# A change to a kernel

A Trainium2 kernel in raw Bass. Each change is traced through the code before it is run; then its result is given, and at the end why.

## The inputs

From the reference program:

~~~python
D_MODEL = 1024
BATCH = 1
SEQ = 256
DEPTH = 2
GRID_W = 64
CTX_LEN = 256
HEAD_DIM = 64
ROPE_BASE = 10000.0
NORM_EPS = 1e-6
NEG_INF = -1e30
Q_BLOCK = 128
DIFF_HEADS = 4
DIFF_WIDTH = DIFF_HEADS * 2 * HEAD_DIM
NA_HEADS = 8
NA_WIDTH = NA_HEADS * HEAD_DIM
NA_MAX_ROWS = 8
NA_COLS = 16
AB_Q_COLS = DIFF_WIDTH + NA_WIDTH
AB_IN = 3 * DIFF_WIDTH + 3 * NA_WIDTH
AB_OUT = DIFF_WIDTH + NA_WIDTH
GQA_HEADS = 16
GQA_KV_HEADS = 4
GQA_GROUP = GQA_HEADS // GQA_KV_HEADS
SWA_WINDOW = 128
C_Q_COLS = GQA_HEADS * HEAD_DIM
C_KV_COLS = GQA_KV_HEADS * HEAD_DIM
C_IN = C_Q_COLS + 2 * C_KV_COLS
FFN_HIDDEN = (8 * D_MODEL + 3 * 256 - 1) // (3 * 256) * 256
N_EVEN = (DEPTH + 1) // 2
N_ODD = DEPTH // 2
DEPTH_2 = 4
N_MIXERS = 3
MEM_LEN = 256
BLOCK = 128
ROPE_THETA = 10000.0
NEG = -1e30
LN_EPS = 1e-5
RMS_EPS = 1e-6
A_HEADS = 16
A_KV_HEADS = 4
A_HEAD_DIM = 64
A_WINDOW = 128
LRU_WIDTH = D_MODEL
LRU_BLOCKS = 4
LRU_BLOCK_W = LRU_WIDTH // LRU_BLOCKS
LRU_CONV = 4
LRU_C = 8.0
def setup_inputs(seed=0):
    out = dict(first_inputs(seed))
    for name, value in second_inputs(seed + 1).items():
        if name != "x":
            out[name + "_2"] = value
    return out
def setup_inputs(seed=0):
    import zlib
    import numpy as np
    out = dict(_drawn_inputs(seed))
    spreads = {}
    factors = {'norm_g': 8.0,
     'diff_lambda': 8.0,
     'diff_sub_g': 8.0,
     'na_rpb': 8.0,
     'attn_sinks': 8.0,
     'final_g': 5.481,
     'a_sinks_2': 7.629,
     'b_conv_b_2': 8.0,
     'b_b_rgate_2': 38.513,
     'b_b_igate_2': 8.0,
     'c_q_norm_2': 8.0,
     'c_kv_norm_2': 8.0,
     'f_conv_b_2': 8.0}
    for name, (base, spread) in spreads.items():
        noise = np.random.default_rng([zlib.crc32(name.encode()), seed]).standard_normal(out[name].shape)
        drawn = base * np.exp(spread * noise) if base else spread * noise
        out[name] = jnp.asarray(drawn.astype(out[name].dtype))
    for name, factor in factors.items():
        out[name] = (out[name] * factor).astype(out[name].dtype)
    return out
~~~

## The kernel

This version passes the check below. Parts that the changes do not touch are left out, as marked.

~~~python
import math
from contextlib import ExitStack
import numpy as np
import concourse.bass as bass
from concourse import mybir
P = 128
T = 256
D = 1024
# ... lines 9 to 16 stand in the diff
LOOPS = (FT - 2) // BODY - 1
PEELED = range(2 + BODY * LOOPS, FT)
N_COND = P + 4 * (KD - 1)
EPS_RMS = 1e-6
EPS_LN = 1e-5
FAR = 1e30
HD = 64
ALPHA = (2.0 * 4) ** 0.25
# ... lines 25 to 46 left out
    at, n = {}, 0
    for name, size in sizes:
        at[name] = n
# ... lines 50 to 54 left out
def constants():
# ... lines 56 to 70 left out
    out[:, CONSTS["ident"]:][:, :P] = np.eye(P, dtype=np.float32)
# ... lines 72 to 79 left out
    out[:, CONSTS["na"]:][:, :384] = np.where((kc >= start) & (kc < start + 16), 0.0, FAR)
    return out
def unit_bases():
    stages = [("ada0a", 16), ("ab", 32 - 8), ("ada0b", 48), ("ab_out", 8), ("ffn_x0", 66), ("ffn_c0", 66),
              ("c_in", 12), ("ada1", 32), ("c_out", 8), ("ffn_x1", 66), ("mem", 16)]
    for l in range(LAYERS2):
        kind = l % 3
        stages += [[(f"a{l}", 12), (f"a{l}_out", 8)],
# ... lines 88 to 94 stand in the diff
        n += size
    return at, n
UNITS, N_UNITS = unit_bases()
COLS, N_COLS = column_layout()
class Ledger:
    def __init__(self):
        self.at = {}
    def begin(self, semaphores):
# ... lines 103 to 105 left out
    def mark(self, semaphore, *event):
        name = self.name_of[id(semaphore)]
        self.count[name] += 1
        self.at[event] = (name, self.count[name])
        return semaphore, 1
    def when(self, *event):
        if event not in self.at:
            if self.final:
                raise KeyError(event)
            return next(iter(self.semaphores.values())), 1
        name, value = self.at[event]
        return self.semaphores[name], value
def write_program(nc, ins, out, ledger):
# ... lines 119 to 123 left out
    mark, when = ledger.mark, ledger.when
    with ExitStack() as ctx:
        def sb(name, cols, dt=fp32):
            return ctx.enter_context(nc.sbuf_tensor(name, [P, cols], dt))
        xt = sb("xt", 8 * 2 * T)
        high = sb("high", 8 * 2 * T, fp32r)
        low = sb("low", 8 * 2 * T, fp32r)
        qt = sb("qt", 8 * 2 * T)
        kt = sb("kt", 8 * 2 * T)
# ... lines 133 to 142 stand in the diff
        consts = sb("consts", N_CONSTS)
        mods = sb("mods", 2 * 96)
        gains = sb("gains", 2 * 2 * 2 * KD)
        cond = sb("cond_silu", 2 * KD)
        cond4 = sb("cond4", N_COND, fp32r)
        ada_rows = sb("ada_rows", 512)
        ada_cols = sb("ada_cols", 16)
        small = sb("small", 96)
        soft = sb("soft", 112)
        neg_sinks = sb("neg_sinks", 48)
        ones = sb("ones", P)
        mean_of = sb("mean_of", P)
        rstd = sb("rstd", 2 * T)
        var = sb("var", 2 * T)
        sums = qt[:, 0:2 * T]
        banks = [ctx.enter_context(nc.psum_tensor(f"bank{b}", [P, 512], fp32)) for b in range(8)]
# ... lines 159 to 162 left out
        loaded = [sem(f"unit_loaded_{s}") for s in range(RING)]
        unit_high = sem("unit_high")
        unit_ready = sem("unit_ready")
        unit_used = sem("unit_used")
# ... lines 167 to 172 left out
        stats_ready = sem("stats_ready")
# ... lines 174 to 179 left out
        y_ready = sem("y_ready")
        act_done = sem("act_done")
        dve_done = sem("dve_done")
# ... lines 183 to 192 left out
        def X(k, s, n=T):
            return xt[:, 2 * T * k + T * s:2 * T * k + T * s + n]
# ... lines 195 to 212 left out
        def const(name, n, at=0):
            return consts[:, CONSTS[name] + at:CONSTS[name] + at + n]
        def sq(k):
            return scr[:, T * k:T * (k + 1)]
# ... lines 217 to 383 left out
        def ffn_base(name):
            return FT * FFNS.index(name)
        def conv_index(name):
            return FFNS.index(name) - 3
        with nc.Block() as block:
            @block.sync
            def _(sp):
                sp.dma_start(cols[:, :], ins["cols"]).then_inc(columns_loaded, 16)
                stream = ins["units"]
                for u in range(RING):
                    sp.dma_start(whole(ring, u), stream[u]).then_inc(loaded[u], 16)
# ... lines 395 to 405 stand in the diff
                    sp.dma_start(out[k], X(k, 0)).then_inc(stored, 16)
                sp.wait_ge(stored, 16 * KD)
            @block.tensor
            def _(pe):
                reader = {}
                state = {"owed": 0}
                def claim(b):
                    if b in reader:
                        pe.wait_ge(*when(*reader.pop(b)))
                def wait_unit(u):
                    pe.wait_ge(unit_ready, u + 1)
                def release(mm):
                    if state["owed"]:
                        mm.then_inc(unit_used, 1)
                        state["owed"] -= 1
                def product(out, w, x, start, stop, **more):
                    first = pe.matmul(out, w[0], x[0], start=start, stop=False, **more)
                    pe.matmul(out, w[0], x[1], start=False, stop=False, **more)
                    return first, pe.matmul(out, w[1], x[0], start=False, stop=stop, **more)
                def wait_high(u):
                    pe.wait_ge(unit_high, u + 1)
                def product_high(out, w, x, start):
                    first = pe.matmul(out, w[0], x[0], start=start, stop=False)
# ... lines 429 to 432 left out
                def project(st, u0, n_tiles, src, n, depth=KD, ready=None, base=0, per_unit=1, after=None):
                    width = P * per_unit
                    opened = 0
                    if ready and per_unit == 1:
                        opened = min(3, n_tiles)
                        for k in range(depth):
                            pe.wait_ge(*when(*ready(k)))
                            for m in range(opened):
                                if k == 0:
                                    wait_unit(u0 + m)
# ... lines 443 to 517 left out
                def rotate(st, m, slot=0):
# ... lines 519 to 521 left out
                    pe.matmul(banks[b][:, 0:T], const("swap", P), turned(slot + m), start=True, stop=True
                              ).then_inc(*mark(rot_ready, st, "rot", m))
                    reader[b] = (st, "rope", m)
                def stats(st, tiles=KD):
                    for k in range(tiles):
                        if k == 0:
                            claim(7)
                        pe.wait_ge(*when(st, "sq", k))
                        mm = pe.matmul(banks[7][:, T:2 * T], ones[:, :], sq(k), start=(k == 0),
                                       stop=(k == tiles - 1), skip_group_check=True)
                    mm.then_inc(*mark(stats_ready, st, "stats"))
                    reader[7] = (st, "statsread")
                def by_token(x, at, first=False, last=False):
                    for i in range(2):
                        mm = pe.matmul(banks[6][:, at + i:at + i + 1], x[:, P * i:P * (i + 1)], mean_of[:, 0:1],
                                       start=first and i == 0, stop=last, skip_group_check=True)
                    return mm
                def spread(st):
                    for name, b, at in (("mean", 7, 0), ("scale", 6, 6)):
# ... lines 541 to 558 stand in the diff
                    last = KD - 1
                    def after(m):
                        if m < last:
                            return
                        pe.wait_ge(*when(st, "sqsum"))
                        by_token(sums[:, 0:T], 0, first=True)
                        by_token(sums[:, T:2 * T], 2)
                        pe.wait_ge(*when(st, "z", last))
                        by_token(src(last), 0, last=True)
                        pe.wait_ge(*when(st, "sq", last))
                        by_token(sq(last), 2, last=True).then_inc(*mark(stats_ready, st, "stats"))
                        reader[5] = (st, "sqsum")
                        reader[6] = (st, "statsread")
                        spread(st)
                    return after
                def stats_both(st, part=range(KD)):
                    for k in part:
                        if k == 0:
                            claim(7)
                        pe.wait_ge(*when(st, "sq", k))
                        mm = pe.matmul(banks[7][:, :], ones[:, :], sq2(k), start=(k == 0), stop=(k == KD - 1))
                    if k == KD - 1:
                        mm.then_inc(*mark(stats_ready, st, "stats"))
                        reader[7] = (st, "statsread")
                def stats_summed(st, n=T):
                    squares = banks[7][:, 2 * T - n:2 * T]
                    last = KD - 1
                    def after(m):
# ... lines 587 to 589 left out
                        pe.wait_ge(*when(st, "sqsum"))
                        pe.matmul(squares, ones[:, :], sums[:, 2 * T - n:2 * T], start=True, stop=False,
                                  skip_group_check=True)
                        pe.wait_ge(*when(st, "sq", last))
                        pe.matmul(squares, ones[:, :], (sq if n == T else sq2)(last), start=False, stop=True,
                                  skip_group_check=True).then_inc(*mark(stats_ready, st, "stats"))
# ... lines 596 to 598 left out
                def attention(st, items, needs, ada=None):
                    shallow = ada is not None
                    ahead = 1 if shallow else 2
                    last = len(items) - 1
# ... lines 603 to 673 left out
                                                  o_sb(s, width * i + P * o, P), const("ident", P))
# ... lines 675 to 709 left out
                def ffn(name, src, ready):
                    u0, base = UNITS[name], ffn_base(name)
# ... lines 712 to 718 left out
                    def gate_up(r, t, halves=(0, 1)):
                        if t >= 2:
                            pe.wait_ge(hid_ready, r * BODY + (base + t - 1))
                        for half in halves:
                            u = gate_unit(t) + half
                            out = banks[4 + t % 2][:, T * half:T * (half + 1)]
                            pe.wait_ge(unit_high, r * (3 * BODY) + (u + 1))
                            for k in range(KD):
                                one = product_high(out, unit(u, k * P, P), src(k), k == 0)
                                if k == 0:
                                    one.then_inc(unit_used, 1)
                            pe.wait_ge(unit_ready, r * (3 * BODY) + (u + 1))
# ... lines 731 to 733 left out
                    def down(r, t, first=False, last=False):
                        u = down_unit(t)
                        pe.wait_ge(unit_ready, r * (3 * BODY) + (u + 1))
                        pe.wait_ge(hid_ready, r * BODY + (base + t + 1))
                        for mo in range(KD):
                            one, mm = product(banks[mo // 2][:, T * (mo % 2):T * (mo % 2) + T], unit(u, P * mo, P),
                                              hid_split(t), first and mo % 2 == 0, last, skip_group_check=True)
                            if mo == 0:
                                one.then_inc(unit_used, 1)
# ... lines 743 to 745 left out
                    for k in range(KD):
                        pe.wait_ge(*when(*ready(k)))
                        for m in range(3):
                            if k == 0:
                                wait_unit(u0 + m)
                            one, mm = product(banks[4 + m // 2][:, T * (m % 2):T * (m % 2) + T], unit(u0 + m, k * P, P),
                                              src(k), k == 0 and m != 1, k == KD - 1, skip_group_check=True)
                            if (k == 0 and m == 0) or (k == KD - 1 and m):
                                one.then_inc(unit_used, 1)
# ... lines 755 to 814 left out
                for l in range(LAYERS2):
# ... lines 816 to 853 left out
                    else:
# ... lines 855 to 866 left out
                        for n in range(4):
# ... lines 868 to 877 left out
                            reader[n] = (st, "vout", n)
# ... lines 879 to 882 left out
                    project(st + "o", UNITS[st + "_out"], 8, split(0), T, ready=attended,
                            after=stats_tokens(f"ln{l}0", xin))
                    project(f"x{l}q", UNITS[f"x{l}_q"], 8, split(0), T, ready=lambda k, l=l: (f"ln{l}0", "x", k))
                    mem_needs = [(f"x{l}q", "out", 7)] + ([("mem", "out", 7), ("mem", "vout", 7)] if l == 0 else [])
                    attention(f"x{l}t", mem_items(), mem_needs)
                    project(f"x{l}o", UNITS[f"x{l}_out"], 8, split(0), T,
                            ready=lambda k, l=l: (f"x{l}t", "o", k // 2),
                            after=stats_tokens(f"ln{l}1", xin))
                    ffn(f"f{l}", split(0), lambda k, l=l: (f"ln{l}1", "x", k))
                    stats_ffn(f"ln{l}2", xin)
            @block.scalar
            def _(act):
                act.dma_start(consts[:, :], ins["consts"]).then_inc(consts_loaded, 16)
# ... lines 896 to 904 stand in the diff
                    for m in tiles:
                        feed(u0 + m // per_unit)
                        act.wait_ge(*when(st, "proj", m))
                        d = dst(m)
                        act.activation(d, banks[m % 4][:, 0:d.shape[1]], ACT.Copy, scale=scale
                                       ).then_inc(*mark(act_done, st, "out", m))
                def context_half(st, tiles, dst, u0, scale=1.0):
                    for m in tiles:
                        feed(u0 + m)
                        act.wait_ge(*when(st, "proj", m))
                        act.activation(dst(m)[:, T:2 * T], banks[m % 4][:, T:2 * T], ACT.Copy, scale=scale
                                       ).then_inc(*mark(act_done, st, "half", m))
                def feed_each(u0, n):
                    for m in range(n):
                        feed(u0 + m)
                def high_of(st, event, src, s=0, tiles=KD, at=0):
                    for k in range(tiles):
                        act.wait_ge(*when(st, event, k))
                        act.activation(hi(at + k, s), src(k), ACT.Copy).then_inc(*mark(act_done, st, "high", k))
                def gelu(st, tiles, u0):
                    for i, m in enumerate(tiles):
                        feed(u0 + i)
                        act.wait_ge(*when(st, "proj", i))
                        act.activation(vt[:, 2048 + T * m:2048 + T * (m + 1)], banks[i % 4][:, 0:T],
                                       ACT.Gelu_apprx_tanh).then_inc(*mark(act_done, st, "out", i))
                def ada_rows_out(l, g, u):
                    feed(u + 3)
                    act.wait_ge(*when("ada", l, g))
                    act.activation(ada_rows[0:4, :], banks[7][0:4, :], ACT.Copy).then_inc(*mark(act_done, "ada_rows", l, g))
                def ada_cols_out(l, g):
# ... lines 935 to 937 left out
                    act.activation(ada_cols[:, :], banks[7][:, 0:16], ACT.Copy
                                   ).then_inc(*mark(act_done, "ada_colsread", l, g))
                def squares(st, src, tiles=KD, u0=None):
                    for k in range(tiles):
                        if u0 is not None:
                            feed(u0 + k)
                        act.wait_ge(*when(st, "z", k))
                        act.activation(sq(k), src(k), ACT.Square).then_inc(*mark(act_done, st, "sq", k))
# ... lines 946 to 951 stand in the diff
                    act.activation(var[:, 4:6], var[:, 2:4], ACT.Sqrt, scale=-1.0).then_inc(*mark(act_done, st, "root"))
                def squares_both(st, u0=None):
                    for k in range(KD):
                        if u0 is not None:
                            feed(u0 + k)
                        if st != "n0":
                            act.wait_ge(*when(st + "1", "z", k))
                        act.activation(sq2(k), X2(k), ACT.Square).then_inc(*mark(act_done, st, "sq", k))
                def shifted(st, l, part, s, tiles=range(KD)):
                    for k in tiles:
                        act.wait_ge(*when(st, "t", k))
                        act.activation(hi(k, s), tmp(k), ACT.Identity, bias=mod(l, part, k, s)
                                       ).then_inc(*mark(act_done, st, "high", k))
                def shifted_both(st, l, part):
                    for k in range(KD):
                        for s in range(2):
                            act.wait_ge(*when(f"{st}{s}", "t", k))
                            act.activation(hi(k, s), tmp(k, s), ACT.Identity, bias=mod(l, part, k, s)
                                           ).then_inc(*mark(act_done, f"{st}{s}", "high", k))
                def affine(st, i):
                    for k in range(KD):
                        bias = col("ln_b", KD * i + k)
                        act.wait_ge(*when(st, "t", k))
                        act.activation(hi(k, 0), tmp(k), ACT.Identity, bias=bias
                                       ).then_inc(*mark(act_done, st, "high", k))
                        act.activation(X(k, 0), tmp(k), ACT.Identity, bias=bias
                                       ).then_inc(*mark(act_done, st, "value", k))
                def attention(st, items, ada=None, late=None):
                    shallow = ada is not None
                    ahead = 1 if shallow else 2
                    last = len(items) - 1
                    turn = turn_plan(items, SUB_TURNS if st == "at0" else [])
                    def exps(s, a):
# ... lines 985 to 990 left out
                        for i in range(2):
                            b, at = score_bank(s, a, i, shallow)
                            act.activation(probs(s, a, i, d, shallow), banks[b][:, at:at + d["nk"][i]], ACT.Exp,
                                           bias=one(NB, s, a, i), scale=-1.0, accum_out=one(SM, s, a, i)
                                           ).then_inc(*mark(act_done, st, "exp", s, a, i))
                        sink = d["heads"][a]["sink"]
                        if sink is not None:
                            act.activation(both(ES, s, a), both(NB, s, a), ACT.Exp, bias=cols[:, sink:sink + 1]
                                           ).then_inc(*mark(act_done, st, "es", s, a))
                    def out_pt(s, a):
                        d = items[s]
                        for n, (aa, blocks) in enumerate(fulls(d)):
                            if aa == a and on_scalar(d, n):
                                act.wait_ge(*when(st, "pt", s, n))
                                act.activation(probs_t(n, 0, P * len(blocks)), banks[turn[s, n]][:, 0:P * len(blocks)],
                                               ACT.Copy).then_inc(*mark(act_done, st, "ptout", s, n))
                    def out_high(s):
                        d = items[s]
                        if not d["diff"]:
                            act.wait_ge(*when(st, "ot", s))
                            act.activation(tiles_in(high, d), in_bank(turn[s, "ot"], len(d["tiles"])), ACT.Copy
                                           ).then_inc(*mark(act_done, st, "ohigh", s))
                        else:
# ... lines 1014 to 1018 left out
                            a.then_inc(*mark(act_done, "sub", "ss", m, h))
                    def sub_scale(n):
# ... lines 1021 to 1026 left out
                        a.then_inc(*mark(act_done, "sub", "scaled", n))
                    def sub_high(n):
                        act.wait_ge(*when("sub", "ot", n))
                        act.activation(tiles_in(high, diff_pair(n)), in_bank(turn["sub", n], 2), ACT.Identity,
                                       scale=small[:, 1:2]).then_inc(*mark(act_done, "sub", "high", n))
# ... lines 1032 to 1043 left out
                    for s in range(last + 1):
# ... lines 1045 to 1062 left out
                        if s == 1 and late is not None:
                            feed(late)
                        if st == "at0" and s == SUB_ROOT:
                            act.wait_ge(*when("sub", "var"))
                            act.activation(soft[:, SR:SR + 16], soft[:, SS:SS + 16], ACT.Sqrt
                                           ).then_inc(*mark(act_done, "sub", "root"))
                        if st == "at0" and s in SUB_SCALES:
                            sub_scale(SUB_SCALES.index(s))
                    out_high(last)
                    ada_rest(5 * last + 5)
# ... lines 1073 to 1092 stand in the diff
                                w = COLS["f_conv_w"] + (3 * l + 2) * 2 * FT + FT * half + n
                                bb = COLS["f_conv_b"] + l * 2 * FT + FT * half + n
# ... lines 1095 to 1112 stand in the diff
                        for n in range(2, 2 + BODY):
# ... lines 1114 to 1120 stand in the diff
                act.wait_ge(*when("lam_dots"))
                act.activation(small[:, 2:4], small[:, 4:6], ACT.Exp).then_inc(*mark(act_done, "lam_exp"))
                act.wait_ge(*when("lru_abs"))
                act.activation(sm(LRU_NC, 0, 8), sm(LRU_C, 0, 8), ACT.Exp).then_inc(*mark(act_done, "lru_exp"))
                act.wait_ge(*when("lru_exp1"))
                act.activation(sm(LRU_NC, 0, 8), sm(LRU_C, 0, 8), ACT.Ln).then_inc(*mark(act_done, "lru_ln"))
                for g in range(4):
                    ada_rows_out(0, g, UNITS["ada0a"] + 4 * g)
# ... lines 1129 to 1132 left out
                    if g == 2:
                        root("n0", 2 * T)
                        act.dma_start(nbias[:, :], ins["bias"]).then_inc(bias_loaded, 16)
                shifted_both("n0", 0, 0)
                context_half("ab", range(0, 4), Q2, UNITS["ab"], scale=-HD ** -0.5)
                evacuate("ab", range(4, 8), Q2, UNITS["ab"], scale=-HD ** -0.5)
# ... lines 1139 to 1161 left out
                for k in range(KD):
                    act.activation(hi(k, 0), vt[:, T * k:T * (k + 1)], ACT.Copy).then_inc(*mark(act_done, "mem", "high", k))
# ... lines 1164 to 1169 left out
                for l in range(LAYERS2):
# ... lines 1171 to 1176 left out
                    elif kind == 1:
# ... lines 1178 to 1183 left out
                        for g in range(2):
                            half = HALF_RB if g == 0 else HALF_IB
                            for m in range(8):
# ... lines 1187 to 1189 left out
                                act.activation(dst, banks[m % 4][:, 0:T], ACT.Tanh, scale=0.5, bias=sm(half, m)
                                               ).then_inc(*mark(act_done, st, "gateout", 8 * g + m))
                        u2 = UNITS[st + "_gate2"]
                        for m in range(8):
                            r_t, th = qt[:, T * m:T * (m + 1)], qt[:, 2048 + T * m:2048 + T * (m + 1)]
                            act.wait_ge(*when(st, "gateout", m))
                            act.activation(th, r_t, ACT.Tanh, scale=sm(LRU_NC, m), bias=sm(LRU_NC, m)
                                           ).then_inc(*mark(act_done, st, "th", m))
                        feed(u2)
                        for m in range(8):
                            r_t = qt[:, T * m:T * (m + 1)]
                            act.activation(r_t, r_t, ACT.Exp, scale=sm(LRU_C, m), bias=sm(LRU_C, m)
                                           ).then_inc(*mark(act_done, st, "a", m))
                        feed(u2 + 1)
                        act.wait_ge(*when(st, "1-a2", 7))
                        act.activation(qt[:, 2048:4096], qt[:, 2048:4096], ACT.Sqrt).then_inc(*mark(act_done, st, "mult"))
                        gelu(st + "g2", range(2, 8), u2)
                        high_of(st + "y", "value", lambda m: K1(m))
                    else:
                        st = f"m{l}"
                        spare = lambda m: vt[:, 2048 + T * m:2048 + T * (m + 1)]
                        evacuate(st + "d", range(5), spare, UNITS[st + "_down"])
                        feed(UNITS[st + "_down"] + 5)
                        for name, m0, tiles in (("cq", 0, 3), ("ckv", 3, 2)):
                            if m0:
                                act.wait_ge(*when(st + "cq", "stats"))
                            for k in range(tiles):
                                act.wait_ge(*when(st + "d", "out", m0 + k))
                                act.activation(sq(k), spare(m0 + k), ACT.Square
                                               ).then_inc(*mark(act_done, st + name, "sq", k))
                            root(st + name)
                            high_of(st + name, "t", lambda k: tmp(m0 + k), tiles=tiles, at=m0 + (1 if m0 else 0))
                        evacuate(st + "uq", range(8), Q1, UNITS[st + "_uq"], per_unit=2, scale=-192 ** -0.5)
                        feed_each(UNITS[st + "_uq"] + 4, 2)
                        evacuate(st + "uk", range(8), K1, UNITS[st + "_ukv"], per_unit=4)
                        feed(UNITS[st + "_out"] - 1)
                        attention(st + "t", mla_items())
                    for i in range(2):
                        squares(f"ln{l}{i}", lambda k: X(k, 0), u0=UNITS[st + "_out" if i == 0 else f"x{l}_out"])
                        token_root(f"ln{l}{i}")
                        affine(f"ln{l}{i}", 3 * l + i)
                        if i == 0:
# ... lines 1232 to 1238 stand in the diff
            def _(dve):
                steps_done = [0]
                def link(ins):
                    steps_done[0] += 1
                    ins.then_inc(dve_step, 1)
                    dve.wait_ge(dve_step, steps_done[0])
                def evacuate_v(st, tiles, dst):
                    for n in range(tiles):
# ... lines 1247 to 1249 left out
                def spin(st, m, x, kind, scale=1.0, slot=0, halved=False):
# ... lines 1251 to 1254 left out
                    dve.scalar_tensor_tensor(out=turned(slot + m), in0=b, scalar=-scale, in1=const("sin" + kind, T),
                                             op0=ALU.mult, op1=ALU.mult)
                    dve.scalar_tensor_tensor(out=x, in0=b, scalar=scale, in1=const("cos" + kind, T),
                                             op0=ALU.mult, op1=ALU.mult).then_inc(*mark(dve_done, st, "out", m))
                def rope(st, m, x):
                    dve.wait_ge(*when(st, "rot", m))
                    dve.tensor_tensor(x, banks[4 + m % 2][:, 0:T], x, ALU.add).then_inc(*mark(dve_done, st, "rope", m))
# ... lines 1262 to 1269 left out
                def gather(st, k, mean=False, n=T):
# ... lines 1271 to 1275 left out
                    for name, x, held, final in parts:
                        dve.wait_ge(*when(st, "sq" if name == "sqsum" else "z", k))
                        if k:
                            dve.wait_ge(*when(st, name + "_part", k - 1))
# ... lines 1280 to 1283 left out
                        i.then_inc(*mark(dve_done, st, name if k == KD - 2 else name + "_part", k))
                        if k == KD - 2:
                            ledger.at[(st, name)] = ledger.at[(st, name, k)]
                def norm(st, dim, eps):
                    dve.wait_ge(*when(st, "stats"))
                    dve.tensor_scalar(var[:, 0:T], banks[7][:, T:2 * T], 1.0 / dim, eps, ALU.mult, ALU.add
                                      ).then_inc(*mark(dve_done, st, "var"))
                    ledger.at[(st, "statsread")] = ledger.at[(st, "var")]
                    dve.wait_ge(*when(st, "root"))
                    link(dve.reciprocal(rstd[:, 0:T], rstd[:, 0:T]))
                def centre(st, k):
                    dve.tensor_tensor(tmp(k), X(k, 0), banks[7][:, 0:T], ALU.subtract
                                      ).then_inc(*mark(dve_done, st, "c", k))
                def norm_tokens(st, i):
                    b = banks[6]
                    dve.wait_ge(*when(st, "stats"))
                    dve.tensor_copy(var[:, 0:4], b[:, 0:4]).then_inc(*mark(dve_done, st, "mean"))
                    ledger.at[(st, "statsread")] = ledger.at[(st, "mean")]
                    dve.wait_ge(*when(st, "mean"))
                    dve.tensor_scalar(var[:, 2:3], var[:, 0:1], var[:, 0:1], var[:, 2:3], ALU.mult, ALU.subtract)
# ... lines 1304 to 1313 stand in the diff
                        if k < KD:
                            dve.wait_ge(*when(st, "c", k))
                            dve.scalar_tensor_tensor(out=tmp(k), in0=tmp(k), scalar=col("ln_g", KD * i + k),
                                                     in1=banks[6][:, 0:T], op0=ALU.mult, op1=ALU.mult
                                                     ).then_inc(*mark(dve_done, st, "t", k))
                        if k >= 1 and k - 1 < KD:
                            j = k - 1
                            dve.wait_ge(*when(st, "high", j))
                            dve.scalar_tensor_tensor(out=lo(j, 0), in0=tmp(j), scalar=col("ln_b", KD * i + j),
                                                     in1=hi(j, 0).bitcast(fp32), op0=ALU.add, op1=ALU.subtract
# ... lines 1324 to 1329 left out
                def norm_both(st):
                    dve.wait_ge(*when(st, "stats"))
                    dve.tensor_scalar(var[:, :], banks[7][:, :], 1.0 / D, EPS_RMS, ALU.mult, ALU.add
                                      ).then_inc(*mark(dve_done, st, "var"))
                    ledger.at[(st, "statsread")] = ledger.at[(st, "var")]
                    dve.wait_ge(*when(st, "root"))
                def invert(s):
                    link(dve.reciprocal(rstd[:, T * s:T * (s + 1)], rstd[:, T * s:T * (s + 1)]))
                def scaled(st, l, which, s, part, at=0, tiles=range(KD)):
                    first, end = tiles[0], tiles[-1] + 1
# ... lines 1340 to 1363 left out
                def low_of(st, event, src, s=0, tiles=KD, at=0, part=None):
                    for k in part or range(tiles):
                        dve.wait_ge(*when(st, "high", k))
                        dve.tensor_tensor(lo(at + k, s), src(k), hi(at + k, s).bitcast(fp32), ALU.subtract
                                          ).then_inc(*mark(dve_done, st, event, k))
                def gated(st, src, l, part, s, summed=False):
                    for k in range(KD):
                        dve.wait_ge(*when(src, "proj", k))
# ... lines 1372 to 1376 left out
                def gated_ffn(st, name, l, s):
                    for k in range(KD):
                        dve.wait_ge(*when(name, "y", k // 2))
                        dve.scalar_tensor_tensor(out=X(k, s), in0=banks[k // 2][:, T * (k % 2):T * (k % 2 + 1)],
                                                 scalar=mod(l, 5, k, s), in1=X(k, s), op0=ALU.mult, op1=ALU.add
                                                 ).then_inc(*mark(dve_done, st, "z", k))
                        ledger.at[(name, "zpair", k // 2)] = ledger.at[(st, "z", k)]
                def residual(st, src):
                    for k in range(KD):
                        dve.wait_ge(*when(src, "proj", k))
                        dve.scalar_tensor_tensor(out=X(k, 0), in0=X(k, 0), scalar=ALPHA, in1=banks[k % 4][:, 0:T],
                                                 op0=ALU.mult, op1=ALU.add).then_inc(*mark(dve_done, st, "z", k))
                        ledger.at[(src, "out", k)] = ledger.at[(st, "z", k)]
                        gather(st, k, mean=True)
                def residual_ffn(st, name):
                    for k in range(KD):
                        dve.wait_ge(*when(name, "y", k // 2))
                        dve.scalar_tensor_tensor(out=X(k, 0), in0=X(k, 0), scalar=ALPHA,
# ... lines 1395 to 1400 stand in the diff
                    last = len(items) - 1
                    turn = turn_plan(items, SUB_TURNS if st == "at0" else [])
                    def lowest(s, a):
                        if s > last:
                            return
                        d = items[s]
                        if a >= len(d["heads"]):
# ... lines 1408 to 1494 left out
                    for s in range(last + 1):
# ... lines 1496 to 1509 left out
                        if st == "at0" and s == SUB_ROOT - 1:
                            dve.wait_ge(*when("sub", "ss", 1, 3))
                            dve.tensor_scalar(soft[:, SS:SS + 16], soft[:, SS:SS + 16], 1.0 / P, EPS_RMS, ALU.mult, ALU.add
                                              ).then_inc(*mark(dve_done, "sub", "var"))
                        if st == "at0" and s == SUB_ROOT:
                            dve.wait_ge(*when("sub", "root"))
# ... lines 1516 to 1522 left out
                def ffn(name, aside=None):
                    base = ffn_base(name)
                    def tile(r, n):
                        b = banks[4 + n % 2]
                        if name[0:3] == "ffn":
                            g, u = b[:, 0:T], b[:, T:2 * T]
                        else:
                            g, u = conv_buf(n, 0), conv_buf(n, 1)
                            l = conv_index(name)
                            cb = FT * l
                            dve.wait_ge(conv_base, r * (2 * BODY) + (2 * (cb + n) + 2))
                            for tap in (1, 0):
                                for half in range(2):
                                    w = COLS["f_conv_w"] + (3 * l + tap) * 2 * FT + FT * half + n
                                    lag = 2 - tap
                                    if tap == 0:
                                        dve.wait_ge(conv_step, r * (4 * BODY) + (4 * (cb + n) + 1 + half))
                                    dst = conv_buf(n, half)
                                    dve.scalar_tensor_tensor(out=dst[:, lag:T], in0=b[:, T * half:T * half + T - lag],
                                                             scalar=cols[:, bass.ds(r * BODY + w, 1)], in1=dst[:, lag:T],
                                                             op0=ALU.mult, op1=ALU.add).then_inc(conv_step, 1)
                            dve.wait_ge(conv_step, r * (4 * BODY) + (4 * (cb + n) + 4))
                        dve.wait_ge(tanh_ready, r * BODY + (base + n + 1))
                        conv = name[0:3] != "ffn"
                        dve.scalar_tensor_tensor(out=glu_buf(n, conv), in0=tanh_buf(n, conv), scalar=1.0, in1=g, op0=ALU.add,
                                                 op1=ALU.mult).then_inc(glu_half, 1)
                        dve.wait_ge(glu_half, r * BODY + (base + n + 1))
                        dve.scalar_tensor_tensor(out=hid(n), in0=glu_buf(n, conv), scalar=0.5, in1=u, op0=ALU.mult,
                                                 op1=ALU.mult).then_inc(hid_value, 1)
                        h, l_ = hid_split(n)
                        dve.wait_ge(hid_rounded, r * BODY + (base + n + 1))
                        dve.tensor_tensor(l_, hid(n), h.bitcast(fp32), ALU.subtract).then_inc(hid_ready, 1)
# ... lines 1555 to 1573 left out
                def gains_of(l, which):
                    dve.wait_ge(*when("mods", l, 3 + 6 * which))
                    scale = mods[:, 96 * l + 16 * (1 + 3 * which):96 * l + 16 * (2 + 3 * which)]
# ... lines 1577 to 1777 left out
            def _(pool):
                def low_part(r, u):
                    pool.wait_ge(unit_high, r * RING + (u + 1))
                    pool.tensor_tensor(whole(ring_low, u), whole(ring, u), whole(ring_high, u).bitcast(fp32),
                                       ALU.subtract).then_inc(unit_ready, 1)
# ... lines 1783 to 1869 left out
    for name, at in UNITS.items():
# ... lines 1871 to 1923 left out
~~~

## The check

Each version is built for the chip and then run in the instruction-level simulator with its race detector on. The run must end, and the outputs must be finite and agree with the reference within bounds. A version can fail by a data race, a semaphore race, a deadlock, NaN or inf, wrong values, a read of memory that it has not written, or a refusal by the build. The simulator fills memory that was never written with NaN and refuses most reads of bytes that still belong to an earlier tile. The race detector takes semaphore waits and drains, with what follows from them, as order. Queue order serves between TensorE's matmuls and transposes, except in the row-tile case below; on another engine it does not order a compute instruction's write after an earlier compute instruction's read, whatever the distance. It also counts as data races, when nothing orders them, two engines on one PSUM bank and 32-partition quadrant, reads included; two matmuls from different row tiles of one tiling mode into one bank and quadrant; and two Pool instructions in which different Q7 cores both read or both write the same 16 partitions, the cores being counted from each operand's start partition. A wait on an engine's compute instruction covers its earlier compute instructions. Most reads of SBUF or PSUM bytes last written under another tensor's name are refused, padding included.

## Change 1, to the kernel above

~~~diff
--- before.py
+++ after.py
@@ -9,8 +9,7 @@
 KD = D // P
 UNIT = 1024
 UC = UNIT // KD
-RING = 6
-AHEAD = 5
+RING = 4
 FF = 2816
 FT = FF // P
 BODY = 4
@@ -88,7 +87,7 @@
                    [(f"b{l}_u", 8), (f"b{l}_gate", 2), (f"b{l}_gates", 4), (f"b{l}_gate2", 6), (f"b{l}_out", 8)],
                    [(f"m{l}_down", 6), (f"m{l}_uq", 6), (f"m{l}_ukv", 4), (f"m{l}_out", 8)]][kind]
         stages += [(f"x{l}_q", 8), (f"x{l}_out", 8), (f"f{l}", 66)]
-    stages += [("spare", AHEAD - 1)]
+    stages += [("spare", 3)]
     at, n = {}, 0
     for name, size in stages:
         at[name] = n
@@ -133,10 +132,9 @@
         vt = sb("vt", 4 * D)
         nbias = sb("nbias", 8 * 384)
         scr = sb("scr", 5120)
-        ring_at = nc.sbuf_base
         ring = sb("ring", RING * UNIT)
-        ring_low = nc.alloc_sbuf_tensor_at("ring_low", [P, RING * UNIT], fp32r, offset=ring_at)
         ring_high = sb("ring_high", RING * UNIT, fp32r)
+        ring_low = sb("ring_low", RING * UNIT, fp32r)
         hid_high = sb("hid_high", 2 * T, fp32r)
         hid_low = sb("hid_low", 2 * T, fp32r)
         cols = sb("cols", N_COLS)
@@ -395,11 +393,11 @@
                 rounds = N_UNITS // RING
                 with sp.Fori(1, rounds) as r:
                     for s in range(RING):
-                        sp.wait_ge(unit_used, r * RING + (s + 1 - RING))
+                        sp.wait_ge(unit_ready, r * RING + (s + 1 - RING))
                         sp.dma_start(whole(ring, s), stream[bass.ds(r * RING + s, 1), :, :].rearrange("a p n -> p (a n)")
                                      ).then_inc(loaded[s], 16)
                 for u in range(rounds * RING, N_UNITS):
-                    sp.wait_ge(unit_used, u + 1 - RING)
+                    sp.wait_ge(unit_ready, u + 1 - RING)
                     sp.dma_start(whole(ring, u), stream[u]).then_inc(loaded[u % RING], 16)
                 for k in range(KD):
                     sp.wait_ge(*when("final", "x", k))
@@ -541,18 +539,23 @@
                         claim(b)
                         pe.wait_ge(*when(st, name))
                         for i in range(2):
-                            mm = pe.matmul(banks[b][:, P * i:P * (i + 1)], var[:, at + i:at + i + 1].broadcast_to([P, P]),
-                                           const("ident", P), start=(i == 0), stop=True, skip_group_check=True)
+                            mm = pe.transpose(banks[b][:, P * i:P * (i + 1)], var[:, at + i:at + i + 1].broadcast_to([P, P]),
+                                              const("ident", P))
                         mm.then_inc(*mark(stats_ready, st, name + "_row"))
                         reader[b] = (st, name + "_read")
                 def stats_ffn(st, src):
                     claim(6)
-                    for k in range(KD):
+                    for k in range(KD // 2):
                         pe.wait_ge(*when(st, "z", k))
-                        by_token(src(k), 0, first=(k == 0), last=(k == KD - 1))
+                        by_token(src(k), 0, first=(k == 0))
                         pe.wait_ge(*when(st, "sq", k))
-                        mm = by_token(sq(k), 2, last=(k == KD - 1))
-                    mm.then_inc(*mark(stats_ready, st, "stats"))
+                        by_token(sq(k), 2)
+                    pe.wait_ge(*when(st, "zsum"))
+                    by_token(sums[:, 0:T], 0, last=True)
+                    pe.wait_ge(*when(st, "sqsum"))
+                    by_token(sums[:, T:2 * T], 2, last=True).then_inc(*mark(stats_ready, st, "stats"))
+                    reader[4] = (st, "zsum")
+                    reader[5] = (st, "sqsum")
                     reader[6] = (st, "statsread")
                     spread(st)
                 def stats_tokens(st, src):
@@ -896,9 +899,11 @@
                 act.dma_start(xt[:, :], ins["x"]).then_inc(x_loaded, 16)
                 fed = [0]
                 def feed(u):
-                    while fed[0] < min(u + AHEAD, N_UNITS):
+                    while fed[0] < min(u + RING, N_UNITS):
                         v = fed[0]
                         act.wait_ge(loaded[v % RING], 16 * (v // RING + 1))
+                        if v >= RING:
+                            act.wait_ge(unit_used, v - RING + 1)
                         act.activation(whole(ring_high, v), whole(ring, v), ACT.Copy).then_inc(unit_high, 1)
                         fed[0] += 1
                 def evacuate(st, tiles, dst, u0, per_unit=1, scale=1.0):
@@ -946,6 +951,13 @@
                 def root(st, n=T):
                     act.wait_ge(*when(st, "var"))
                     act.activation(rstd[:, 0:n], var[:, 0:n], ACT.Sqrt).then_inc(*mark(act_done, st, "root"))
+                def squares_ffn(st):
+                    for k in range(KD):
+                        act.wait_ge(*when(st, "z", k))
+                        if k == KD // 2:
+                            act.activation(banks[4][:, 0:T], X(k, 0), ACT.Copy).then_inc(*mark(act_done, st, "zheld"))
+                        act.activation(banks[5][:, 0:T] if k == KD // 2 else sq(k), X(k, 0), ACT.Square
+                                       ).then_inc(*mark(act_done, st, "sq", k))
                 def token_root(st):
                     act.activation(rstd[:, 0:1], mean_of[:, 0:1], ACT.Sqrt)
                     act.wait_ge(*when(st, "var"))
@@ -1073,20 +1085,19 @@
                 def ffn(name, aside=None):
                     base = ffn_base(name)
                     u0 = UNITS[name]
-                    assert fed[0] == u0 + AHEAD - 1
-                    feed(u0)
-                    def tile(r, n, fed_ahead=False):
+                    assert fed[0] == u0 + RING - 1
+                    def tile(r, n):
                         b = banks[4 + n % 2]
                         def feed_tile(units):
                             for e in units:
                                 u = u0 + 3 * n + e
                                 act.wait_ge(loaded[u % RING], r * (48 * BODY // RING) + 16 * (u // RING + 1))
+                                act.wait_ge(unit_used, r * (3 * BODY) + (u - RING + 1))
                                 act.activation(whole(ring_high, u), whole(ring, u), ACT.Copy).then_inc(unit_high, 1)
                         act.wait_ge(gu_ready, r * BODY + (base + n + 1))
                         if name[0:3] == "ffn":
                             act.activation(tanh_buf(n, False), b[:, 0:T], ACT.Tanh, scale=0.5).then_inc(tanh_ready, 1)
-                            if not fed_ahead:
-                                feed_tile([4])
+                            feed_tile([3])
                         else:
                             l = conv_index(name)
                             for half in range(2):
@@ -1095,18 +1106,17 @@
                                 act.activation(conv_buf(n, half), b[:, T * half:T * (half + 1)], ACT.Identity,
                                                scale=cols[:, bass.ds(r * BODY + w, 1)],
                                                bias=cols[:, bass.ds(r * BODY + bb, 1)]).then_inc(conv_base, 1)
-                            if not fed_ahead:
-                                feed_tile([4])
+                            feed_tile([3])
                             act.wait_ge(conv_step, r * (4 * BODY) + (4 * (FT * l + n) + 3))
                             act.activation(tanh_buf(n, True), conv_buf(n, 0), ACT.Tanh, scale=0.5).then_inc(tanh_ready, 1)
-                        feed_tile([5])
+                        feed_tile([4])
                         if n == FT - 1:
                             act.wait_ge(unit_used, u0 + 3 * FT - 2)
                         act.wait_ge(hid_value, r * BODY + (base + n + 1))
                         act.activation(hid_split(n)[0], hid(n), ACT.Copy).then_inc(hid_rounded, 1)
-                        feed_tile([6])
+                        feed_tile([5])
                     for n in range(2):
-                        tile(0, n, fed_ahead=n == 0)
+                        tile(0, n)
                         if aside:
                             aside(n)
                     with act.Fori(0, LOOPS) as r:
@@ -1114,7 +1124,7 @@
                             tile(r, n)
                     for n in PEELED:
                         tile(0, n)
-                    fed[0] = u0 + 3 * FT + AHEAD - 1
+                    fed[0] = u0 + 3 * FT + 3
                 act.wait_ge(columns_loaded, 16)
                 act.activation(cond[:, :], cols[:, COLS["cond"]:COLS["cond"] + 16], ACT.Tanh, scale=0.5
                                ).then_inc(*mark(act_done, "cond_tanh"))
@@ -1232,7 +1242,7 @@
                             evacuate(f"x{l}q", range(8), Q1, UNITS[f"x{l}_q"], scale=-256 ** -0.5)
                             attention(f"x{l}t", mem_items())
                     ffn(f"f{l}")
-                    squares(f"ln{l}2", lambda k: X(k, 0))
+                    squares_ffn(f"ln{l}2")
                     token_root(f"ln{l}2")
                     affine(f"ln{l}2", 3 * l + 2)
             @block.vector
@@ -1304,10 +1314,10 @@
                     link(dve.tensor_scalar(var[:, 3:4], var[:, 1:2], var[:, 1:2], var[:, 3:4], ALU.mult, ALU.subtract))
                     dve.tensor_scalar(var[:, 2:4], var[:, 2:4], 0.0, EPS_LN, ALU.min, ALU.subtract
                                       ).then_inc(*mark(dve_done, st, "var"))
+                    dve.wait_ge(*when(st, "root"))
+                    dve.reciprocal(var[:, 6:8], var[:, 4:6]).then_inc(*mark(dve_done, st, "scale"))
                     dve.wait_ge(*when(st, "mean_row"))
                     centre(st, 0)
-                    dve.wait_ge(*when(st, "root"))
-                    dve.reciprocal(var[:, 6:8], var[:, 4:6]).then_inc(*mark(dve_done, st, "scale"))
                     centre(st, 1)
                     dve.wait_ge(*when(st, "scale_row"))
                     for k in range(KD + 2):
@@ -1395,6 +1405,18 @@
                                                  in1=banks[k // 2][:, T * (k % 2):T * (k % 2 + 1)],
                                                  op0=ALU.mult, op1=ALU.add).then_inc(*mark(dve_done, st, "z", k))
                         ledger.at[(name, "zpair", k // 2)] = ledger.at[(st, "z", k)]
+                    dve.wait_ge(*when(st, "z", KD - 1))
+                    for event, held, x, at in (("zsum", banks[4][:, 0:T], lambda k: X(k, 0), 0), ("sqsum", banks[5][:, 0:T], sq, T)):
+                        for k in range(KD // 2 + 1, KD):
+                            if event == "sqsum":
+                                dve.wait_ge(*when(st, "sq", k))
+                            if k == KD // 2 + 1:
+                                dve.wait_ge(*(when(st, "zheld") if event == "zsum" else when(st, "sq", k - 1)))
+                            else:
+                                dve.wait_ge(*when(st, event + "_part", k - 1))
+                            dve.tensor_tensor(sums[:, at:at + T] if k == KD - 1 else held, held, x(k), ALU.add
+                                              ).then_inc(*mark(dve_done, st, event if k == KD - 1 else event + "_part",
+                                                               *([] if k == KD - 1 else [k])))
                 def attention(st, items, ada=None):
                     shallow = ada is not None
                     ahead = 1 if shallow else 2
~~~

### Trace

1. Hunks in order.
 - RING 6→4, AHEAD dropped. The spare stage becomes 3 units.
 - `ring_low` becomes its own tensor instead of lying on `ring`.
 - SP reload waits on `unit_ready` instead of `unit_used`.
 - `spread` uses `pe.transpose` into banks 7 and 6.
 - `stats_ffn` takes tiles 0-3 singly and 4-7 through `sums`, and sets `reader[4]` and `reader[5]`.
 - `feed` and `feed_tile` wait on `unit_used`.
 - `squares_ffn` is new and writes banks 4 and 5.
 - Act `ffn` feeds offsets 3, 4, 5 and ends with `fed` at +3.
 - `norm_tokens` moves the reciprocal ahead of `centre(st, 0)`.
 - `residual_ffn` builds zsum and sqsum on Vector.

2. Space. Before: two buffers of 6 × 4 KiB = 48 KiB per partition. After: three of 4 × 4 KiB = 48 KiB. There is no growth.

3. Can SP overwrite `ring` too early? Unit u waits `unit_ready >= u - 3`, so Pool's subtraction for unit u-4 is done. Pool waited on `unit_high`, so Act's read is done too. PE now reads only the high and low tensors; the reload is ordered.

4. Can Act overwrite `ring_high` under PE? `act.wait_ge(unit_used, v - RING + 1)` for v = 4 asks for 1. In the ffn code each unit's first matmul increments, as in `if k == 0: one.then_inc(unit_used, 1)`, so value j means units 0..j-1 are finished; the Trainium skill says matmuls start and complete in program order. For v = 4, unit 0 is finished. Pool's own read of that slot ended before PE's `unit_ready` wait.

5. Is `ring_low` protected, given that Pool waits on `unit_high` alone? Pool's write for u follows `unit_high` u+1, which follows Act's `unit_used` wait for u-3, so PE has finished with the low part of u-4. The chain holds.

6. Does the tighter wait deadlock? The old `feed(u)` needed, through the load, `unit_used >= u-1`; now the last fed unit u+3 needs `unit_used >= u`, the start of unit u. In `evacuate`, `feed(u0 + m)` stands before the wait for proj m. PE starts unit u0+m once it is fed (an earlier call did that) and its bank's reader m-4 is done, which, where Act evacuates tile m-4, is earlier in Act's queue. In `squares`, bank k%4 is freed by z k-4, which is also earlier. `ada_rows_out` feeds u+3 and then waits for the whole group anyway.

7. The LRU calls `feed(u2)` and `feed(u2 + 1)` stand after the gate outputs that free the banks, and `feed(UNITS[st + "_out"] - 1)` stands after uk is evacuated. The `late` and `ada_rest` arguments and their PE side are left out.

8. FFN by hand. The three opening units give `unit_used` u0 at the first matmul and u0+1, u0+2 at the last k. Tile 0 feeds 3, 4, 5, needing u0, u0+1, u0+2: met without hid 0. The `gate_unit` and `down_unit` lines are left out; the head and the 66 units fit the order g0, up0, g1, up1, d0, g2, up2, d1. Under that order tile 1 feeds 6, 7, 8, needing the starts of up1, d0 and g2. d0 needs hid 0, already produced; g2 waits `hid_ready` base+1, which is also hid 0.

9. Middle and last trips. Up to tile 19, tile n needs 3n (up n), 3n+1 (down n-1, hid n-1) and 3n+2 (gate n+1, hid n-1). Tile 21 needs 63, 64 and 65; the last is down 21, needing hid 21, and `feed_tile([5])` follows the rounding of hid 21. No cycle appears.

10. Counts. Twelve units per loop body are 3 loads per slot, 48 increments; `48 * BODY // RING` is 48. 12 is a multiple of 4, so slots repeat. `fed` starts at u0+3, agreeing with the assertion after a `feed(u0 - 1)`, and ends at next u0 + 3. The final ffn feeds three spare units, which `("spare", 3)` supplies.

11. Is the transpose legal and equal in value? Input is fp32 `var` broadcast to [128, 128], with an fp32 identity and an fp32 bank. Result [p, j] is var[j], the same row as before. The second transpose clears the bank's written bits, not its data; the Trainium skill calls transposes packed into one bank fine, because nothing accumulates. Bank 6 statistics are read before `claim(b)` lets the scale row in.

12. Moved reciprocal: it waits for root, which needs only `var`. PE's mean row needs only "mean". PE sends the scale row after "scale". No circular wait arises.

13. `squares_ffn`. At k = 4 Act writes bank 4 (value) and bank 5 (square), both fp32. Could tile 20 or 21 still be read there? Act's `when(st, "z", k)` follows DVE work behind y, down 21 and hid 21, hence all gate/up reads and writes. Act's own tanh or conv reads are behind `tanh_ready` and `conv_base`, on which DVE waited. Meanwhile DVE's remaining z steps touch banks 2 and 3, and PE touches bank 6.

14. Vector sums. zsum k = 5 waits "zheld", 6 waits part 5, 7 waits part 6 and writes `sums[:, 0:T]`. sqsum k = 5 waits sq 5 and sq 4, and 6 and 7 wait their part and sq. Each add has one PSUM and one SBUF input, which is legal. While Act writes bank 5, DVE is at bank 2, 3 or 4, since its first access to bank 5 waits for sq 4. sq(4) is not written in `scr`, but no printed line of this path reads it: PE reads 0-3, DVE 5-7.

15. Does `sums`, lying in `qt`, collide? Earlier Q reads precede the ffn. Later Act writes come after root, hence after "stats", after PE read the sums.

16. PE totals. X 0-3 plus zsum covers eight tiles, and likewise the squares. Start is only at k = 0, i = 0, and the last products carry stop. The events "zsum" and "sqsum" exist under the names used by `reader[4]` and `reader[5]`. PE waits do not feed DVE's z loop, so nothing is circular.

17. Weighing. No fault follows from the printed lines. The riskiest access is Pool's write to the separate `ring_low`, closed by `act.wait_ge(unit_used, v - RING + 1)`; next is the tighter feed inside unseen attention and `late` calls, where a hang would be the likely failure. The forecast is a pass.

Verdict before the run: it passes the check (chance of passing: 77 in 100).

### Result

The version passed the check. It also gave the right result on a Trainium2 chip.

## Why change 1 passed

A near version failed with a data race:

~~~text
RaceCondition: Single-core race (core 0)
READ(xt) without proper synchronization with prior op WRITE(xt) which is DVE instruction #1331, but this READ is only synchronized with DVE instructions through #1330.
Prior Instruction I-22565 : DVE TensorScalarPtr wait:S[y_ready]>=15 out=[dt.float32@xt_set+2560:[[4096, 128], [1, 256]]] in=[dt.float32@xt_set+2560:[[4096, 128], [1, 256]], 1.681792830507429, dt.float32@bank2_set+256:[[512, 128], [1, 256]]] op0=AluOpType.mult reverse0=False op1=AluOpType.add reverse1=False apply_transpose=False is_tensor_scalar_addr=False is_scalar_tensor_tensor=True is_tensor_tensor_scan=False negate_second_output=False  update:S[dve_done]++1
[cut]
~~~

From that version to this one:

~~~diff
--- before.py
+++ after.py
@@ -1406,4 +1406,5 @@
                                                  op0=ALU.mult, op1=ALU.add).then_inc(*mark(dve_done, st, "z", k))
                         ledger.at[(name, "zpair", k // 2)] = ledger.at[(st, "z", k)]
+                    dve.wait_ge(*when(st, "z", KD - 1))
                     for event, held, x, at in (("zsum", banks[4][:, 0:T], lambda k: X(k, 0), 0), ("sqsum", banks[5][:, 0:T], sq, T)):
                         for k in range(KD // 2 + 1, KD):
~~~

The place most easily broken is Vector reading its own new `xt` values. `residual_ffn` writes `X(k, 0)` for k = 0 to 7, then the zsum adds read `X(5, 0)`, `X(6, 0)` and `X(7, 0)`. The first add's other wait, `when(st, "zheld")`, follows Act's wait for z 4 only, so it proves Vector through k = 4. The line `dve.wait_ge(*when(st, "z", KD - 1))` covers z 7 and, since a wait on an engine's compute instruction covers its earlier compute instructions, z 5 and z 6.

The near version lacks exactly that line. Its message names the write at `xt_set+2560`, which is 512 × 5, with `bank2_set+256`: the residual step for k = 5, instruction #1331. The read is covered only through #1330, likely z 4. The message cuts off the reading instruction; likely it is the zsum add at k = 5.

The message and the skill page bear on one rule: for the check, a Vector read after a Vector write of the same bytes needs a wait or an explicit drain. The page measured stale reads between consecutive operations and says one intervening operation removes them. Here z 6 and z 7 intervene, so chip harm from the near version is open (not run). The sqsum reads were closed separately: `dve.wait_ge(*when(st, "sq", k))`.

The trace in hindsight. The forecast was right. Step 14 decided the new Vector sums, but it listed only "zheld", the parts and the squares. It never asked what orders the reads of `X(5, 0)` to `X(7, 0)` after Vector's own writes, and never quoted the wait for z 7, the one line that separates this version from the failing one. Step 17 named `ring_low` as the riskiest access instead.

No step's conclusion is false here, but a reason in step 4 is. Step 4 says that in the ffn each unit's first matmul increments `unit_used`; the second and third opening units increment at `k == KD - 1` instead, as step 8 says. Steps 7, 8 and 17 rested on left-out lines for the LRU gates, the unit order and the `late` feeds; the run ended, so the doubt about a hang there is settled for this build.

To carry over. When a change adds Vector reads of data the same engine has just written, check that a wait or an explicit drain covers the last such write; a wait routed through another engine covers writes only up to the last one that engine had waited for, itself or through further engines.
